# A change to a kernel

A Trainium2 kernel in Tile for eight cores. Each change is traced through the code before it is run; then its result is given, and at the end why.

## The inputs

From the reference program:

~~~python
D_MODEL = 1024
BATCH = 1
SEQ = 256
DEPTH = 2
D_FF = 2816
GDN_HEADS = 8
GDN_DK = 128
GDN_DV = 128
GDN_CONV = 4
CHUNK = 64
CNV_CH = 1024
CNV_K = 31
W_Q = GDN_HEADS * GDN_DK
W_K = GDN_HEADS * GDN_DK
W_V = GDN_HEADS * GDN_DV
W_Z = GDN_HEADS * GDN_DV
W_BETA = GDN_HEADS
W_A = GDN_HEADS
W_GLU = 2 * CNV_CH
W_GATE = 2 * D_MODEL
SPLITS = [int(s) for s in np.cumsum([W_Q + W_K + W_V, W_Z, W_BETA, W_A, W_GLU])]
P_IN = W_Q + W_K + W_V + W_Z + W_BETA + W_A + W_GLU + W_GATE
RMS_EPS = 1e-6
LN_EPS = 1e-5
kernel_name = "hybrid_gdn_conformer_macaron_sandwich"
_drawn_inputs = setup_float32
def setup_float32(seed: int = 0) -> dict:
    key = jax.random.key(0)
    ks = iter(jax.random.split(key, 40))
    def nrm(shape, scale):
        return jax.random.normal(next(ks), shape, jnp.float32) * scale
    def gain(shape):
        return 1.0 + 0.02 * jax.random.normal(next(ks), shape, jnp.float32)
    L = DEPTH
    inp = {}
    inp["x"] = nrm((BATCH, SEQ, D_MODEL), 1.0)
    inp["ffn1_norm_pre"] = gain((L, D_MODEL))
    inp["ffn1_norm_post"] = gain((L, D_MODEL))
    inp["ffn1_w_in"] = nrm((L, D_MODEL, 2 * D_FF), D_MODEL ** -0.5)
    inp["ffn1_w_out"] = nrm((L, D_FF, D_MODEL), D_FF ** -0.5)
    inp["mix_norm_pre"] = gain((L, D_MODEL))
    inp["mix_norm_post"] = gain((L, D_MODEL))
    inp["mix_w_in"] = nrm((L, D_MODEL, P_IN), D_MODEL ** -0.5)
    inp["gdn_conv_w"] = nrm((L, GDN_CONV, W_Q + W_K + W_V), GDN_CONV ** -0.5)
    inp["gdn_a_log"] = jnp.log(jax.random.uniform(next(ks), (L, GDN_HEADS), jnp.float32, 1.0, 16.0))
    dt = jnp.exp(jax.random.uniform(next(ks), (L, GDN_HEADS), jnp.float32, np.log(1e-3), np.log(1e-1)))
    inp["gdn_dt_bias"] = dt + jnp.log(-jnp.expm1(-dt))
    inp["gdn_norm_w"] = gain((L, GDN_DV))
    inp["gdn_w_o"] = nrm((L, GDN_HEADS * GDN_DV, D_MODEL), (GDN_HEADS * GDN_DV) ** -0.5)
    inp["cnv_pw1_b"] = nrm((L, W_GLU), 0.02)
    inp["cnv_dw_w"] = nrm((L, CNV_K, CNV_CH), CNV_K ** -0.5)
    inp["cnv_dw_b"] = nrm((L, CNV_CH), 0.02)
    inp["cnv_ln_g"] = gain((L, CNV_CH))
    inp["cnv_ln_b"] = nrm((L, CNV_CH), 0.02)
    inp["cnv_w_o"] = nrm((L, CNV_CH, D_MODEL), CNV_CH ** -0.5)
    inp["cnv_b_o"] = nrm((L, D_MODEL), 0.02)
    inp["mix_w_out"] = nrm((L, D_MODEL, D_MODEL), D_MODEL ** -0.5)
    inp["ffn2_norm_pre"] = gain((L, D_MODEL))
    inp["ffn2_norm_post"] = gain((L, D_MODEL))
    inp["ffn2_w_in"] = nrm((L, D_MODEL, 2 * D_FF), D_MODEL ** -0.5)
    inp["ffn2_w_out"] = nrm((L, D_FF, D_MODEL), D_FF ** -0.5)
    return inp
def setup_float32(seed=0):
    import zlib
    import numpy as np
    out = dict(_drawn_inputs(seed))
    spreads = {}
    factors = {'ffn1_norm_post': 3.46,
     'mix_norm_post': 2.728,
     'gdn_norm_w': 10.726,
     'cnv_pw1_b': 3.37,
     'cnv_ln_g': 24.252,
     'cnv_ln_b': 23.626,
     'ffn2_norm_pre': 4.155,
     'ffn2_norm_post': 16.931,
     'cnv_b_o': 17.458}
    for name, (base, spread) in spreads.items():
        noise = np.random.default_rng([zlib.crc32(name.encode()), seed]).standard_normal(out[name].shape)
        drawn = base * np.exp(spread * noise) if base else spread * noise
        out[name] = __import__('jax').numpy.asarray(drawn.astype(out[name].dtype))
    for name, factor in factors.items():
        out[name] = (out[name] * factor).astype(out[name].dtype)
    return out
def setup_inputs():
    return {k: jnp.asarray(v).astype(jnp.bfloat16) for k, v in setup_float32(0).items()}
~~~

## The kernel

This version passes the check below. Parts that the changes do not touch are left out, as marked.

~~~python
import numpy as np
import concourse.bass as bass
from concourse import mybir
F32 = mybir.dt.float32
BF = mybir.dt.bfloat16
I32 = mybir.dt.int32
AF = mybir.ActivationFunctionType
ALU = mybir.AluOpType
CORES = ("core_a", "core_b", "hbm")
GROUPS = [list(range(8))]
L = 2
NT = 128
T8 = NT // 8
BIG = 1.0e30
LN2 = 0.6931471805599453
RS_C = 0.5 * LN2 / 2.0 ** 23
RS_B = 0.5 * LN2 * (127.0 - 0.0430)
NEWT = 1.000165
EXP_SET = "exp_and_others"
def input_shard_spec():
    return {
        "ffn1_w_out": (None, CORES, None),
# ... lines 23 to 34 left out
def kernel(tc, ins, outs):
    from contextlib import ExitStack
    with ExitStack() as es:
        K(tc, ins, outs, es).run()
# ... lines 39 to 53 left out
    dims = dict(sizes)
# ... lines 55 to 71 left out
class Lazy:
    def __init__(self, vt, chain, ids, parts=None):
        self.vt, self.chain, self.ids = vt, chain, ids
        self.parts = parts or (0, vt.shape[0])
    def _with(self, step, ids, parts=None):
        return Lazy(self.vt, self.chain + [step], ids, parts or self.parts)
    def __getitem__(self, idx):
        tup = idx if isinstance(idx, tuple) else (idx,)
        n = [i if isinstance(i, (int, slice)) else slice(None) for i in tup]
        p0, p1 = self.parts
        a, b, _ = n[0].indices(p1 - p0)
        n[0] = slice(None)
        return self._with(("getitem", (idx,), {}), self.ids[tuple(n)], (p0 + a, p0 + b))
    def rearrange(self, pattern, **kw):
        return self._with(("rearrange", (pattern,), kw), _rearrange(self.ids, pattern, **kw))
    def unsqueeze(self, axis):
        return self._with(("unsqueeze", (axis,), {}), np.expand_dims(self.ids, axis))
    def bitcast(self, dt):
        return self._with(("bitcast", (dt,), {}), self.ids)
    def to_broadcast(self, shape):
        return self._with(("to_broadcast", (shape,), {}), np.broadcast_to(self.ids, [1] + list(shape[1:])))
    def resolve(self):
        x = self.vt.real()
        for name, a, kw in self.chain:
            x = x[a[0]] if name == "getitem" else getattr(x, name)(*a, **kw)
        return x
class VTile:
    def __init__(self, plan, pool, shape, dt, name, tag, bufs, psum):
        self.plan, self.pool, self.shape, self.dt = plan, pool, shape, dt
        self.name, self.tag, self.bufs, self.psum = name, tag, bufs, psum
        self.tile, self.log, self.users, self.left, self.pe = None, [], set(), 0, None
        self.base = np.arange(int(np.prod(shape[1:]))).reshape([1] + list(shape[1:]))
    def __getitem__(self, idx):
        return Lazy(self, [], self.base)[idx]
    def real(self):
        if self.tile is None:
            self.tile = self.pool.tile(self.shape, self.dt, name=self.name, tag=self.tag)
        return self.tile
class Op:
    def __init__(self, n, eng, emit, dur, lat):
        self.n, self.eng, self.emit, self.dur, self.lat = n, eng, emit, dur, lat
        self.pred, self.succ, self.tiles, self.extra = {}, [], set(), []
        self.prio = self.ready = self.start = self.end = self.bonus = 0.0
        self.move = self.cols = 0
        self.alts, self.lat0 = [], lat
        self.inst = None
class Engine:
    def __init__(self, plan, key, real):
        self.plan, self.key, self.real = plan, key, real
    def __getattr__(self, method):
        def call(*a, **kw):
            return self.plan.record(self.key, getattr(self.real, method), method, a, kw)
        return call
class Plan:
    def __init__(self, tc):
        self.tc, nc = tc, tc.nc
        self.ops = []
        self.bonus = 0.0
        self.tensor = Engine(self, "PE", nc.tensor)
        self.vector = Engine(self, "DVE", nc.vector)
        self.scalar = Engine(self, "ACT", nc.scalar)
        self.gpsimd = Engine(self, "POOL", nc.gpsimd)
        self.sync = Engine(self, "SP", nc.sync)
    def cost(self, key, method, w, r, kw):
        n = max([x.ids.size for x in w + r] or [1])
        psum = any(x.vt.psum for x in w + r)
        f32 = any(x.vt.dt == F32 for x in w + r)
        if key == "PE":
            n = w[0].ids.size
            if r[0].vt.dt == BF:
                return (30 if n == 1 else max(56, n)) / 2400.0, 0.2
            return (max(128, 2 * n) if method == "transpose" else max(256, 4 * n)) / 2400.0, 0.2
        if key == "ACT":
            aps = any(isinstance(kw.get(k), Lazy) for k in ("scale", "bias"))
            return (0.051 if psum else 0.093) + n * 0.83e-3 + (0.09 if aps else 0) + (0.09 if "accum_out" in kw else 0), 0.18
        if key == "DVE":
            return 0.065 + n * (1.04e-3 if psum or f32 else 0.52e-3), 0.14
        return 0.1 + n * 2.6e-3, 0.15
    def record(self, key, fn, method, a, kw):
        w = [kw[k] for k in ("out", "accum_out") if isinstance(kw.get(k), Lazy)]
        r = [x for k, x in kw.items() if k not in ("out", "accum_out") and isinstance(x, Lazy)]
        for i, x in enumerate(a):
            if isinstance(x, Lazy):
                (w if i == 0 and "out" not in kw else r).append(x)
        val = lambda x: x.resolve() if isinstance(x, Lazy) else x
        emit = lambda: fn(*[val(x) for x in a], **{k: val(x) for k, x in kw.items()})
        if "dma" in method:
            x = (w + r)[0]
            op = self.add(key, emit, 0.5 if key == "POOL" else 0.42, 2.0, w, r)
            op.move = x.ids.size * 128 * (2 if x.vt.dt == BF else 4) / 335e3
            return op
        dur, lat = self.cost(key, method, w, r, kw)
        op = self.add(key, emit, dur, lat, w, r)
        if key == "PE":
            op.cols = w[0].ids.size
        return op
    def add(self, key, emit, dur, lat, w, r):
        op = Op(len(self.ops), key, emit, dur, lat)
        op.bonus = self.bonus
        for x in r:
            self.touch(op, x, False)
        for x in w:
            self.touch(op, x, True)
        self.ops.append(op)
        return op
    def touch(self, op, x, write):
        vt = x.vt
        mask = np.zeros(vt.base.size, bool)
        mask[x.ids.ravel()] = True
        p0, p1 = x.parts
        for o, m, wr, a, b in vt.log:
# ... lines 183 to 195 left out
        vt.users.add(op)
    def mm(self, out, pairs, first=True, last=True):
        n = len(pairs)
        cyc = 1.0 if pairs[0][0].vt.dt == BF else 4.0
        k = np.mean([p[0].ids.shape[0] for p in pairs])
        def emit():
            o = out.resolve()
            for i, (a, b) in enumerate(pairs):
                r = self.tensor.real.matmul(o, a.resolve(), b.resolve(), start=(first and i == 0), stop=(last and i == n - 1))
            return r
        cols = out.ids.size
        op = self.add("PE", emit, n * max(64, cols * cyc) / 2400.0, 0.2, [out], [x for p in pairs for x in p])
        op.cols = n * cols * (1 if cyc == 1 else 4)
        op.ninst = n
        return op
    def copy(self, out, src, scale=None, bias=None):
        kw = dict(out=out, in_=src)
        akw, f = dict(kw), AF.Copy
        if bias is not None:
            akw["bias"], f = bias, AF.Identity
        if scale is not None:
            akw["scale"] = scale
        akw["func"] = f
        if scale is None and bias is None:
            method, vkw = "tensor_copy", kw
        else:
            one, op = (scale, ALU.mult) if scale is not None else (bias, ALU.add)
            two = bias if scale is not None else None
            method, vkw = "tensor_scalar", dict(out=out, in0=src, scalar1=one, scalar2=two, op0=op)
            if two is not None:
                vkw["op1"] = ALU.add
        op = self.record("DVE", getattr(self.tc.nc.vector, method), method, (), vkw)
        act = self.tc.nc.scalar.activation
        val = lambda x: x.resolve() if isinstance(x, Lazy) else x
        emit = lambda: act(**{k: val(x) for k, x in akw.items()})
        dur, lat = self.cost("ACT", "activation", [out], [src], akw)
        op.alts = [(op.eng, op.emit, op.dur, op.lat), ("ACT", emit, dur, lat)]
        return op
    def after(self, op, *others, lat=0.1):
        for o in others:
            op.pred[o] = max(op.pred.get(o, 0.0), lat)
            op.extra.append(o)
    TICK, ENTRY = 3.413, 3060
    def schedule(self):
        ops = self.ops
        for o in ops:
            o.wait = len(o.pred)
            for p, lat in o.pred.items():
                p.succ.append((o, lat))
        for o in reversed(ops):
            o.prio = o.dur + o.move + max([s.prio + lat for s, lat in o.succ] or [0.0])
        for o in ops:
            o.prio += o.bonus
# ... lines 249 to 254 left out
        free, pend, cols = {}, {}, {}
        def push(o):
            for e in [a[0] for a in o.alts] or [o.eng]:
                pend.setdefault(e, []).append(o)
        dma, win = 0.0, []
# ... lines 260 to 325 left out
    WARM = 4400
# ... lines 327 to 342 left out
    def emit(self):
        order = self.schedule()
        E = mybir.EngineType
        info = mybir.DependencyInfo(mybir.DependencyClass.Sync, mybir.DependencyReason.DATA)
        with self.tc.manual_schedule(engines={E.PE, E.Activation, E.DVE, E.SP}):
            for o in order:
                o.inst = o.emit()
                for p in o.extra:
                    self.tc.add_manual_dep(o.inst.ins, p.inst.ins.name, info, reason="gate")
class K:
    def __init__(self, tc, ins, outs, es):
        self.tc, self.rnc, self.ins, self.out = tc, tc.nc, ins, outs[0]
        self.nc = Plan(tc)
        self.cp = es.enter_context(tc.sbuf_pool(name="const", bufs=1))
        self.w1 = es.enter_context(tc.sbuf_pool(name="work1", bufs=1))
        self.wk = es.enter_context(tc.sbuf_pool(name="work", bufs=2))
        self.ps = es.enter_context(tc.psum_pool(name="ps", bufs=7))
        self.pw = es.enter_context(tc.psum_pool(name="pw", bufs=1))
        self.n = 0
    LEAD = 4.0
    def groups(self):
        for g in range(2):
            self.nc.bonus = self.LEAD if g == 0 else 0.0
            yield g
        self.nc.bonus = 0.0
    def const(self, shape, dt, name, tag=None):
        return VTile(self.nc, self.cp, shape, dt, name, tag or name, 1, False)
    def work(self, shape, dt, tag):
        self.n += 1
        two = tag[:-1] in ("W", "T", "Y", "fth", "fgu") or tag in ("send", "hid", "cq", "cg")
        return VTile(self.nc, self.wk if two else self.w1, shape, dt, f"{tag}_{self.n}", tag, 2 if two else 1, False)
    def psm(self, shape, dt=F32):
        self.n += 1
        return VTile(self.nc, self.ps, shape, dt, f"ps_{self.n}", "ps", 7, True)
    pmm = psm
    def rsq(self, x, shape, tag):
        xi = x.bitcast(I32)
        y2, y0, r = (self.work(shape, F32, tag + n) for n in ("_s", "_y", "_r"))
        self.nc.scalar.activation(y2[:], xi, AF.Exp, bias=self.rsb2[:], scale=-2.0 * RS_C)
        self.nc.scalar.activation(y0[:], xi, AF.Exp, bias=self.rsb[:], scale=-RS_C)
        self.nc.vector.scalar_tensor_tensor(r[:], x, -0.5 * NEWT, y2[:], op0=ALU.mult, op1=ALU.mult)
        self.nc.vector.scalar_tensor_tensor(r[:], r[:], 1.5 * NEWT, y0[:], op0=ALU.add, op1=ALU.mult)
        return r
    def exchange(self, dst, src, stream, **kw):
        def emit():
            d, x = dst.resolve(), src.resolve()
            with self.tc.collective(replica_groups=GROUPS, shared_outs=[d], sems=1, stream=stream) as cc:
                (recv,) = cc.sems
                inc = cc.remote_dma_broadcast_einops(d, x, remote_sem=recv, **kw)
                cc.wait_inc(recv, inc, acquire=[d])
        size = dst.ids.size * 128 * (2 if dst.vt.dt == BF else 4)
        op = self.nc.add("CC", emit, 0.4, 0.35, [dst], [src])
        op.move = size / 360e3
        return op
    def gather(self, dst, src, pattern, stream):
        return self.exchange(dst, src, stream, repeat=pattern)
    def alltoall(self, dst, src, pattern, stream):
        return self.exchange(dst, src, stream, rearrange=pattern)
    def load_x(self, g):
        t = self.const([128, 1024], BF, f"xtok{g}")
        self.nc.sync.dma_start(out=t[:], in_=self.ins["x"][0, g * NT:(g + 1) * NT, :])
        self.xtok.append(t)
    def load_own(self):
        self.xown = self.const([2 * T8, 1024], BF, "xown")
        for g in range(2):
            self.nc.gpsimd.dma_start(out=self.xown[g * T8:(g + 1) * T8, :],
                                     in_=self.ins["x"][0, bass.ds(self.pid_p * T8 + g * NT, T8), :])
    def load_pre(self):
        self.r0 = self.const([16, 128], BF, "rows0")
        self.nc.scalar.dma_start(out=self.r0[:], in_=self.ins["ffn1_norm_pre"][:, :].rearrange("l (m p) -> (l m) p", p=128))
    def load_taps(self):
        nc, ins = self.nc, self.ins
        self.r3 = self.const([62, 128], BF, "rows3")
        nc.gpsimd.dma_start(out=self.r3[:], in_=ins["cnv_dw_w"][:, :, :].rearrange("l t n -> (l t) n"))
        self.r2 = self.const([38, 128], BF, "rows2")
        self.r2_at = {}
        for i, n in enumerate(["cnv_dw_b", "cnv_ln_g", "cnv_ln_b", "cnv_b_o"]):
            nc.gpsimd.dma_start(out=self.r2[24 + 2 * i:26 + 2 * i, :], in_=ins[n][:, :])
            self.r2_at[n] = 24 + 2 * i
    def load_vectors(self):
        nc, ins, gp = self.nc, self.ins, self.nc.gpsimd
# ... lines 424 to 430 left out
        gp.dma_start(out=r2[36:38, :], in_=ins["gdn_norm_w"][:, :])
# ... lines 432 to 438 left out
        gp.dma_start(out=ad[:, 0, :], in_=ins["gdn_a_log"][:, :].rearrange("l o -> o l").to_broadcast([128, 2]))
        gp.dma_start(out=ad[:, 1, :], in_=ins["gdn_dt_bias"][:, :].rearrange("l o -> o l").to_broadcast([128, 2]))
        self.r1, self.ad = r1, ad
    def gated(self, gate, **kw):
        op = self.nc.sync.dma_start(**kw)
        if gate is not None:
            self.nc.after(op, gate)
        return op
# ... lines 447 to 451 left out
        src = ins[name + "_w_in"][l].rearrange("(k p) n -> p k n", p=128)
# ... lines 453 to 463 left out
        so = ins[name + "_w_out"][l]
# ... lines 465 to 469 left out
    def load_mix(self, l, gate=None):
        nc, ins = self.nc, self.ins
        w = self.const([128, 8, 8, 128], BF, f"w_mix_{l}")
        src = ins["mix_w_in"][l].rearrange("(k p) n -> p k n", p=128)
        ba = self.const([128, 8, 16], BF, f"w_ba_{l}")
        self.gated(gate, out=ba[:], in_=src[:, :, 4096:4112])
        wba = self.const([128, 8, 2], BF, f"w_bas_{l}")
# ... lines 477 to 479 left out
        for s in (0, 1, 2, 4, 5, 3, 6, 7):
            for k in range(0, 8, 2):
                self.gated(gate, out=w[:, s, k:k + 2], in_=src[:, k:k + 2, bass.ds(self.pid_s * 128 + offs[s], 128)]).move *= 2
        wo = []
        for n in ("cnv_w_o", "gdn_w_o"):
# ... lines 485 to 489 left out
        for c in range(0, 1024, 512):
            self.gated(gate, out=t[:, c:c + 512], in_=ins["mix_w_out"][l][:, c:c + 512])
        return w, wba, wo[0], wo[1], t
    def build_ident(self):
        nc, gp = self.nc, self.nc.gpsimd
        idf = self.const([128, 128], F32, "identf")
        gp.memset(idf[:], 0.0)
        gp.affine_select(idf[:], idf[:], pattern=[[-1, 128]], compare_op=ALU.not_equal, fill=1.0, base=0, channel_multiplier=1)
        self.idf = idf
        self.idb = self.const([128, 128], BF, "identb")
        gp.tensor_copy(self.idb[:], idf[:])
        self.rsb = self.const([128, 1], F32, "rsb")
        nc.vector.memset(self.rsb[:], RS_B)
        self.rsb2 = self.const([128, 1], F32, "rsb2")
        nc.vector.memset(self.rsb2[:], 2.0 * RS_B)
        p0 = self.psm([128, 16], BF)
        nc.tensor.transpose(p0[:], self.r0[:], self.idb[0:16, 0:16])
        self.pre0 = self.const([128, 16], F32, "pre0")
        nc.vector.tensor_copy(self.pre0[:], p0[:])
    def build_consts(self):
        nc, gp = self.nc, self.nc.gpsimd
        self.ones_mean = self.const([128, 128], BF, "ones_mean")
        gp.memset(self.ones_mean[:], 1.0 / 1024)
        self.ones_col = self.const([128, 1], BF, "ones_col")
        gp.memset(self.ones_col[:], 1.0)
        self.onesf = self.const([128, 128], F32, "onesf")
        gp.memset(self.onesf[:], 1.0)
        hi = 1.02233886718750e-3
        self.epsr = self.const([128, T8], BF, "epsr")
        gp.memset(self.epsr[:], (1024e-6 - hi) / 127)
        gp.memset(self.epsr[0:1, :], hi)
        self.triu = self.const([128, 128], F32, "triu")
        gp.affine_select(self.triu[:], self.onesf[:], pattern=[[1, 128]], compare_op=ALU.is_ge, fill=0.0, base=0, channel_multiplier=-1)
        zb = self.const([128, 128], BF, "zb")
        gp.memset(zb[:], 0.0)
        self.zb = zb
        self.big1 = self.const([128, 128], BF, "big1")
        gp.affine_select(self.big1[:], zb[:], pattern=[[-1, 128]], compare_op=ALU.is_gt, fill=BIG, base=0, channel_multiplier=1)
        self.big2 = self.const([128, 128], BF, "big2")
        gp.affine_select(self.big2[:], zb[:], pattern=[[1, 128]], compare_op=ALU.is_ge, fill=-BIG, base=0, channel_multiplier=-1)
        pj = self.const([128, 2, 128], I32, "pj")
        gp.iota(pj[:, 0, :], pattern=[[0, 128]], base=0, channel_multiplier=1)
        gp.iota(pj[:, 1, :], pattern=[[1, 128]], base=0, channel_multiplier=0)
        nc.vector.tensor_tensor(pj[:, 0, :], pj[:, 0, :], pj[:, 1, :], op=ALU.bitwise_xor)
        mk = self.const([128, 4, 128], BF, "masks")
        for i in range(4):
            nc.vector.tensor_scalar(mk[:, i, :], pj[:, 0, :], float(1 << max(0, 2 * i - 1)), -1.0, op0=ALU.is_ge, op1=ALU.mult)
        for i in range(3):
            nc.vector.tensor_tensor(mk[:, i, :], mk[:, i, :], mk[:, i + 1, :], op=ALU.subtract)
        self.masks = mk
    def build_vectors(self):
        nc, v = self.nc, self.nc.vector
        p1 = self.psm([128, 80], BF)
        nc.tensor.transpose(p1[:], self.r1[:], self.idb[0:80, 0:80])
        c1 = self.const([128, 5, 2, 8], F32, "cols1")
        v.tensor_copy(c1[:].rearrange("p a b c -> p (a b c)"), p1[:])
        for i in (0, 4):
            v.tensor_scalar(c1[:, i], c1[:, i], 0.5, None, op0=ALU.mult)
        self.nw = {n: c1[:, i] for i, n in enumerate(self.norm_names)}
        self.nw["ffn1_norm_pre"] = self.pre0[:].rearrange("p (l m) -> p l m", l=2)
        p2 = self.psm([128, 38], BF)
        nc.tensor.transpose(p2[:], self.r2[:], self.idb[0:38, 0:38])
        c2 = self.const([128, 38], F32, "cols2")
        v.tensor_copy(c2[:], p2[:])
        self.c2 = c2
        self.c2h = self.const([128, 38], F32, "cols2h")
# ... lines 556 to 559 left out
        p3 = self.psm([128, 62], BF)
        nc.tensor.transpose(p3[:], self.r3[:], self.idb[0:62, 0:62])
        self.c3 = self.const([128, 62], F32, "cols3")
        v.tensor_scalar(self.c3[:], p3[:], 0.5, None, op0=ALU.mult)
        self.dq = [self.const([128, 3, 4, 128], BF, f"dq{l}") for l in range(L)]
        self.dc = [self.const([128, 31, 128], BF, f"dc{l}") for l in range(L)]
        self.build_diag(0)
        adf = self.const([128, 2, 2], F32, "adf")
        v.tensor_copy(adf[:], self.ad[:])
        self.dtb = adf[:, 1, :]
        ea = self.const([128, 2], F32, "nega")
        nc.scalar.activation(ea[:], adf[:, 0, :], AF.Exp)
        v.tensor_scalar(ea[:], ea[:], -1.0, None, op0=ALU.mult)
        self.nega = ea
    def build_diag(self, l, later=None):
        v = self.nc.vector
        cq = self.c2[:, 0:24].rearrange("p (s l t) -> p s l t", s=3, l=2)
        for s in range(3):
            for t in range(4):
                op = v.tensor_scalar(self.dq[l][:, s, t, :], self.idb[:], cq[:, s, l, t:t + 1], None, op0=ALU.mult)
                if later:
                    op.pred[later] = 0.0
        for t in range(31):
            op = v.tensor_scalar(self.dc[l][:, t, :], self.idb[:], self.c3[:, 31 * l + t:31 * l + t + 1], None, op0=ALU.mult)
            if later:
                op.pred[later] = 0.0
    def col(self, name, l):
        a = self.r2_at[name] + l
        return self.c2[:, a:a + 1]
    def half(self, name, l):
        a = self.r2_at[name] + l
        return self.c2h[:, a:a + 1]
    def first(self, g):
        nc, v = self.nc, self.nc.vector
        xt = self.xtok[g]
        junk = self.work([128, 1024], BF, f"xc{g}")
        ss = self.work([128, 1], F32, f"ss{g}")
        if g == 0:
            nc.scalar.activation(junk[:], xt[:], AF.Square, accum_out=ss[:])
        else:
            v.scalar_tensor_tensor(junk[:], xt[:], 1.0, xt[:], op0=ALU.mult, op1=ALU.mult, accum_out=ss[:])
        v.tensor_scalar(ss[:], ss[:], 1.0 / 1024, 1e-6, op0=ALU.mult, op1=ALU.add)
        r = self.rsq(ss[:], [128, 1], f"n{g}")
        dr = self.work([128, 128], BF, f"W{g}")
        v.tensor_scalar(dr[:], self.idb[:], r[:], None, op0=ALU.mult)
        h = self.work([128, 8, 128], BF, f"xc{g}")
        for hm in range(2):
# ... lines 607 to 616 left out
    def own_x(self):
        nc, v = self.nc, self.nc.vector
        p = self.psm([128, 8, 2 * T8], BF)
        for m in range(8):
            nc.tensor.transpose(p[:, m, :], self.xown[:, m * 128:(m + 1) * 128], self.idb[0:2 * T8, 0:2 * T8])
        self.x = []
        for g in range(2):
            t = self.const([128, 8, T8], F32, f"x{g}")
            v.tensor_copy(t[:], p[:, :, g * T8:(g + 1) * T8])
            self.x.append(t)
    def ffn(self, h, w, wo, g, by_k=False):
        nc, v = self.nc, self.nc.vector
        hid = self.work([128, 3, NT], BF, "hid")
# ... lines 630 to 654 left out
    def evac_send(self, p):
        snd = self.work([128, 8, 8, T8], BF, "send")
        for m in range(0, 8, 2):
            o = snd[:, :, m:m + 2, :]
            i = p[m // 4][:, m % 4:m % 4 + 2, :].rearrange("p m (s t) -> p s m t", s=8)
            self.nc.copy(o, i, 0.5)
        return snd
    def boundary(self, snd, g, l, post, pre, lpre):
# ... lines 663 to 667 left out
        sq = self.work([128, 8, T8], BF, f"sq{g}")
        nc.scalar.activation(sq[:], pf[:], AF.Square)
        fw = self.work([128, 8, T8], F32, f"fw{g}")
        self.mark = v.tensor_tensor(fw[:], pf[:], self.nw[post][:, l, :].unsqueeze(2).to_broadcast([128, 8, T8]), op=ALU.mult)
        r = self.rms(sq, g)
        x = self.x[g]
        v.tensor_tensor(fw[:], fw[:], r[:].unsqueeze(1).to_broadcast([128, 8, T8]), op=ALU.mult)
        v.tensor_tensor(x[:], x[:], fw[:], op=ALU.add)
        if pre is None:
            return None
        sq = self.work([128, 8, T8], BF, f"sq{g}")
        nc.scalar.activation(sq[:], x[:], AF.Square)
        xw = self.work([128, 8, T8], F32, f"fw{g}")
        v.tensor_tensor(xw[:], x[:], self.nw[pre][:, lpre, :].unsqueeze(2).to_broadcast([128, 8, T8]), op=ALU.mult)
        r = self.rms(sq, g)
        h = self.work([128, 8, T8], BF, f"hs{g}")
        v.tensor_tensor(h[:], xw[:], r[:].unsqueeze(1).to_broadcast([128, 8, T8]), op=ALU.mult)
        ev = self.work([128, 8, 8 * T8], BF, f"xc{g}")
        self.gather(ev[:], h[:].rearrange("p m t -> p (m t)"), "R p f -> S p R f", f"s{g}")
        e = ev[:].rearrange("p r (m t) -> p r m t", m=8)
        return [e[:, :, m, :] for m in range(8)]
    def rms(self, sq, g):
        nc, v = self.nc, self.nc.vector
        ps = self.psm([128, T8])
        nc.mm(ps[:], [(self.ones_mean[:], self.epsr[:])] + [(self.ones_mean[:], sq[:, m, :]) for m in range(8)])
        return self.rsq(ps[:], [128, T8], f"nb{g}")
    def mix_alloc(self, l):
        v = self.nc.vector
        cq = self.work([128, 3, 3 + 2 * NT], BF, "cq")
        self.nc.gpsimd.memset(cq[:, :, 0:3], 0.0)
        cg = self.work([128, 30 + 2 * NT], BF, "cg")
        self.nc.gpsimd.memset(cg[:, 0:30], 0.0)
        return dict(l=l, cq=cq, cg=cg)
    def mix_decay(self, st, h, wba, g):
        nc, v, l = self.nc, self.nc.vector, st["l"]
        p2 = self.psm([2, 128])
        nc.mm(p2[:], [(wba[:, k, :], h[k]) for k in range(8)])
        ba = self.work([2, 128], F32, f"ba{g}")
        nc.copy(ba[:], p2[:])
        p = self.psm([128, 2])
        nc.tensor.transpose(p[:], ba[:], self.idf[0:2, 0:2])
        th = self.work([128, 1], F32, f"bth{g}")
        nc.scalar.activation(th[:], p[:, 0:1], AF.Tanh, scale=0.5)
        beta = self.work([128, 1], F32, f"beta{g}")
        v.tensor_scalar(beta[:], th[:], 1.0, 0.5, op0=ALU.add, op1=ALU.mult)
        y = self.work([128, 6], F32, f"dy{g}")
        e = self.work([128, 3], F32, f"de{g}")
        v.tensor_scalar(y[:, 0:1], p[:, 1:2], self.dtb[:, l:l + 1], None, op0=ALU.add)
        v.scalar_tensor_tensor(y[:, 1:2], y[:, 0:1], -1.0, y[:, 0:1], op0=ALU.mult, op1=ALU.min)
        nc.scalar.activation(e[:, 0:1], y[:, 1:2], AF.Exp)
        v.tensor_scalar(y[:, 3:4], e[:, 0:1], LN2, 0.0298, op0=ALU.mult, op1=ALU.add)
        v.tensor_scalar(y[:, 2:3], e[:, 0:1], 1.0, None, op0=ALU.add)
        nc.scalar.activation(e[:, 1:2], y[:, 3:4], AF.Exp, scale=-1.0)
        v.scalar_tensor_tensor(y[:, 4:5], e[:, 1:2], y[:, 2:3], y[:, 3:4], op0=ALU.mult, op1=ALU.add)
        nc.scalar.activation(e[:, 2:3], y[:, 4:5], AF.Exp, bias=1.0, scale=-1.0)
        v.scalar_tensor_tensor(y[:, 5:6], e[:, 2:3], y[:, 2:3], y[:, 4:5], op0=ALU.mult, op1=ALU.add)
        gc = self.work([128, 1], F32, f"gc{g}")
        v.scalar_tensor_tensor(gc[:], y[:, 0:1], 0.0, y[:, 5:6], op0=ALU.max, op1=ALU.add)
        v.tensor_scalar(gc[:], gc[:], -2.0, self.nega[:, l:l + 1], op0=ALU.add, op1=ALU.mult)
        pc = self.psm([128, 2])
        nc.tensor.matmul(pc[:, 0:1], self.triu[:], gc[:], start=True, stop=True)
        nc.tensor.matmul(pc[:, 1:2], self.onesf[:], gc[:], start=True, stop=True)
        gcol = self.work([128, 3], F32, f"gcol{g}")
        v.tensor_copy(gcol[:, 0:1], pc[:, 0:1])
        v.tensor_scalar(gcol[:, 1:2], pc[:, 0:1], -1.0, None, op0=ALU.mult)
        v.tensor_copy(gcol[:, 2:3], pc[:, 1:2])
        pg = self.psm([128, 128])
        nc.tensor.matmul(pg[:], gc[:].to_broadcast([128, 128]), self.triu[:], start=True, stop=True)
        df = self.work([128, 2, 128], F32, f"df{g}")
        v.scalar_tensor_tensor(df[:, 0, :], pg[:], gcol[:, 0:1], self.big1[:], op0=ALU.subtract, op1=ALU.add)
        v.scalar_tensor_tensor(df[:, 1, :], pg[:], gcol[:, 0:1], self.big2[:], op0=ALU.subtract, op1=ALU.add)
        dec = self.work([128, 2, 128], BF, f"dec{g}")
        nc.scalar.activation(dec[:, 0, :], df[:, 0, :], AF.Exp, scale=-1.0)
        nc.scalar.activation(dec[:, 1, :], df[:, 1, :], AF.Exp)
        eg = self.work([128, 2], F32, f"eg{g}")
        nc.scalar.activation(eg[:, 0:1], gcol[:, 0:1], AF.Exp)
        nc.scalar.activation(eg[:, 1:2], gcol[:, 1:2], AF.Exp, bias=gcol[:, 2:3])
        st[g, "beta"], st[g, "dec"], st[g, "eg"] = beta, dec, eg
    def proj(self, p, w, s, h):
        self.nc.mm(p, [(w[:, s, k, :], h[k]) for k in range(8)])
    def mix_qkv(self, st, h, w, g):
        nc, v, l = self.nc, self.nc.vector, st["l"]
        seg = (1, 0, 2)
        cq = st["cq"]
        qkv = self.work([128, 3, NT], BF, f"qkv{g}")
        for lo, hi in ((0, 1), (1, 3)):
            p = self.pmm([128, hi - lo, NT])
            for i in range(lo, hi):
                self.proj(p[:, i - lo, :], w, seg[i], h)
                x = cq[:, i, 3 + g * NT:3 + (g + 1) * NT]
                nc.copy(x, p[:, i - lo, :])
            p = self.pmm([128, hi - lo, NT])
            for i in range(lo, hi):
                nc.mm(p[:, i - lo, :], [(self.dq[l][:, seg[i], t, :], cq[:, i, g * NT + t:g * NT + t + NT]) for t in range(4)])
            th = self.work([128, hi - lo, NT], F32, f"qth{g}{lo}")
            nc.scalar.activation(th[:], p[:], AF.Tanh, scale=0.5)
            v.scalar_tensor_tensor(qkv[:, lo:hi, :], th[:], 1.0, p[:], op0=ALU.add, op1=ALU.mult)
        st[g, "qkv"] = qkv
    def mix_glu(self, st, h, w, g):
        nc, v, l = self.nc, self.nc.vector, st["l"]
        p = self.pmm([128, 2, NT])
        self.proj(p[:, 1, :], w, 5, h)
        self.proj(p[:, 0, :], w, 4, h)
        tg = self.work([128, NT], F32, f"gth{g}")
        nc.scalar.activation(tg[:], p[:, 1, :], AF.Tanh, bias=self.col("pw_g", l), scale=0.5)
        ga = self.work([128, NT], F32, f"gla{g}")
        nc.copy(ga[:], p[:, 0, :], bias=self.col("pw_a", l))
        cg = st["cg"]
        v.scalar_tensor_tensor(cg[:, 30 + g * NT:30 + (g + 1) * NT], tg[:], 1.0, ga[:], op0=ALU.add, op1=ALU.mult)
        pc = self.psm([128, NT])
        for t0 in range(0, 31, 4):
            nc.mm(pc[:], [(self.dc[l][:, t, :], cg[:, g * NT + t:g * NT + t + NT]) for t in range(t0, min(31, t0 + 4))],
                  t0 == 0, t0 == 28)
        hc = self.work([128, NT], F32, f"hc{g}")
        nc.copy(hc[:], pc[:], bias=self.col("cnv_dw_b", l))
        pt = self.psm([128, NT])
        nc.tensor.transpose(pt[:], hc[:], self.idf[:])
        ht = self.work([128, NT], F32, f"ht{g}")
        st2 = self.work([128, 2], F32, f"lnst{g}")
        junk = self.work([128, NT], BF, f"lnj{g}")
        nc.scalar.activation(ht[:], pt[:], AF.Identity, accum_out=st2[:, 0:1])
        nc.scalar.activation(junk[:], pt[:], AF.Square, accum_out=st2[:, 1:2])
        sall = self.work([128, 8, 2], F32, f"lnall{g}")
        self.gather(sall[:], st2[:], "R p f -> S p R f", f"c{g}")
        mv = self.work([128, 4], F32, f"lnmv{g}")
        v.tensor_reduce(mv[:, 0:2], sall[:].rearrange("p r f -> p f r"), axis=mybir.AxisListType.X, op=ALU.add)
        v.tensor_scalar(mv[:, 0:2], mv[:, 0:2], 1.0 / 1024, None, op0=ALU.mult)
        v.tensor_tensor(mv[:, 2:3], mv[:, 0:1], mv[:, 0:1], op=ALU.mult)
        xe = self.work([128, 1], F32, f"lnxe{g}")
        v.tensor_tensor(xe[:], mv[:, 1:2], mv[:, 2:3], op=ALU.subtract)
        v.tensor_scalar(xe[:], xe[:], 0.0, 1e-5, op0=ALU.max, op1=ALU.add)
        r = self.rsq(xe[:], [128, 1], f"ln{g}")
        yt = self.work([128, NT], BF, f"yt{g}")
        v.tensor_scalar(yt[:], ht[:], mv[:, 0:1], r[:], op0=ALU.subtract, op1=ALU.mult)
        pt = self.psm([128, NT], BF)
        nc.tensor.transpose(pt[:], yt[:], self.idb[:])
        cs = self.work([128, NT], BF, f"cs{g}")
        ya = self.work([128, NT], F32, f"lny{g}")
        nc.copy(ya[:], pt[:], self.col("cnv_ln_g", l), self.col("cnv_ln_b", l))
        tg = self.work([128, NT], F32, f"gth{g}")
        nc.scalar.activation(tg[:], pt[:], AF.Tanh, bias=self.half("cnv_ln_b", l), scale=self.half("cnv_ln_g", l))
        v.scalar_tensor_tensor(cs[:], tg[:], 1.0, ya[:], op0=ALU.add, op1=ALU.mult)
        ec = self.work([128, 8, NT], BF, f"ec{g}")
        self.gather(ec[:], cs[:], "R p f -> S p R f", f"c{g}")
        st[g, "ec"] = ec
    def mix_gates(self, st, h, w, g):
        nc, v, l = self.nc, self.nc.vector, st["l"]
        p = self.pmm([128, 3, NT])
        self.proj(p[:, 0, :], w, 3, h)
# ... lines 817 to 819 left out
        th = self.work([128, 3, NT], F32, f"zth{g}")
        nc.scalar.activation(th[:], p[:], AF.Tanh, scale=0.5)
        v.scalar_tensor_tensor(zt[:], th[:, 0, :], 1.0, p[:, 0, :], op0=ALU.add, op1=ALU.mult)
        pz = self.psm([128, NT], BF)
        nc.tensor.transpose(pz[:], zt[:], self.idb[:])
        z = self.work([128, NT], BF, f"z{g}")
        nc.copy(z[:], pz[:])
        nc.gpsimd.tensor_scalar(th[:, 2, :], th[:, 2, :], 1.0, 0.5, op0=ALU.add, op1=ALU.mult)
        st[g, "z"], st[g, "ga"] = z, th
    def nilpotent(self, A, T, W, g):
        nc, v = self.nc, self.nc.vector
        pn = self.psm([128, 2, 128])
        nc.tensor.matmul(pn[:, 0, :], W[:], A, start=True, stop=True)
        nc.tensor.matmul(pn[:, 1, :], A, W[:], start=True, stop=True)
        N = self.work([128, 2, 128], BF, f"N{g}")
        for i in range(2):
            nc.copy(N[:, i, :], pn[:, i, :])
        pe = self.psm([128, 128])
        nc.tensor.matmul(pe[:], N[:, 0, :], N[:, 1, :], start=True, stop=True)
        E = self.work([128, 128], BF, f"E{g}")
        v.tensor_tensor(E[:], self.idb[:], pe[:], op=ALU.add)
        return N, E
    def mix_solve(self, st, g):
        nc, v = self.nc, self.nc.vector
        qkv, beta, dec, eg = (st[g, n] for n in ("qkv", "beta", "dec", "eg"))
        k, q, vv = qkv[:, 0, :], qkv[:, 1, :], qkv[:, 2, :]
        sq = self.work([128, 2, NT], BF, f"qsq{g}")
        v.tensor_tensor(sq[:, 1, :], k, k, op=ALU.mult)
        v.tensor_tensor(sq[:, 0, :], q, q, op=ALU.mult)
        pa = self.psm([128, 130])
        nc.tensor.matmul(pa[:, 0:128], k, k, start=True, stop=True)
        nc.tensor.matmul(pa[:, 129:130], sq[:, 1, :], self.ones_col[:], start=True, stop=True)
        pb = self.psm([128, 130])
        nc.tensor.matmul(pb[:, 129:130], sq[:, 0, :], self.ones_col[:], start=True, stop=True)
        nc.tensor.matmul(pb[:, 0:128], k, q, start=True, stop=True)
        cs = self.work([128, 6], F32, f"gcs{g}")
        sk = self.work([128, 1], F32, f"sk{g}")
        v.tensor_scalar(sk[:], pa[:, 129:130], 4e-6, None, op0=ALU.add)
        v.reciprocal(cs[:, 4:5], sk[:])
        v.tensor_tensor(cs[:, 0:1], cs[:, 4:5], beta[:], op=ALU.mult)
        A = self.work([128, 128], BF, f"A{g}")
        v.scalar_tensor_tensor(A[:], pa[:, 0:128], cs[:, 0:1], dec[:, 0, :], op0=ALU.mult, op1=ALU.mult)
        Ao = self.work([128, 4, 128], BF, f"Ao{g}")
        v.tensor_tensor(Ao[:, 0, :], A[:], self.masks[:, 0, :], op=ALU.mult)
        pz = self.psm([128, 128])
        nc.tensor.matmul(pz[:], Ao[:, 0, :], self.idb[:], start=True, stop=True)
        T = self.work([128, 128], BF, f"T{g}")
        v.tensor_tensor(T[:], self.idb[:], Ao[:, 0, :], op=ALU.add)
        W = self.work([128, 128], BF, f"W{g}")
        v.tensor_tensor(W[:], self.idb[:], pz[:], op=ALU.add)
        v.tensor_tensor(Ao[:, 1:4, :], A[:].unsqueeze(1).to_broadcast([128, 3, 128]), self.masks[:, 1:4, :], op=ALU.mult)
        for i in (1, 2):
            N, E = self.nilpotent(Ao[:, i, :], T, W, g)
            pq = self.psm([128, 128])
            nc.mm(pq[:], [(self.idb[:], T[:]), (N[:, 1, :], T[:])])
            Q = self.work([128, 128], BF, f"Q{g}")
            nc.copy(Q[:], pq[:])
            pw = self.psm([128, 2, 128])
            nc.tensor.matmul(pw[:, 0, :], E[:], Q[:], start=True, stop=True)
            nc.tensor.matmul(pw[:, 1, :], Q[:], E[:], start=True, stop=True)
            T = self.work([128, 128], BF, f"T{g}")
            nc.copy(T[:], pw[:, 0, :])
            W = self.work([128, 128], BF, f"W{g}")
            self.solved = nc.copy(W[:], pw[:, 1, :])
        st[g, "solve"] = Ao, T, W
        rk = self.rsq(sk[:], [128, 1], f"rk{g}")
        v.scalar_tensor_tensor(cs[:, 1:2], rk[:], 0.5, beta[:], op0=ALU.mult, op1=ALU.mult)
        v.tensor_tensor(cs[:, 2:3], cs[:, 0:1], eg[:, 0:1], op=ALU.mult)
        v.tensor_scalar(cs[:, 2:3], cs[:, 2:3], -1.0, None, op0=ALU.mult)
        v.tensor_scalar(cs[:, 3:4], pb[:, 129:130], 4e-6, 128.0 * 1e-6, op0=ALU.add, op1=ALU.mult)
        qk = self.work([128, 128], BF, f"qk{g}")
        v.tensor_tensor(qk[:], pb[:, 0:128], dec[:, 1, :], op=ALU.mult)
        pt = self.psm([128, 2, 128], BF)
# ... lines 893 to 901 left out
    def mix_out(self, st, g, wcv, wgd, wmo):
        nc, v, l = self.nc, self.nc.vector, st["l"]
        qk, vb, cs, qkv, eg = (st[g, n] for n in ("qk", "vb", "cs", "qkv", "eg"))
        Ao, T, W = st[g, "solve"]
        if g == 1:
            S = st["S"]
# ... lines 908 to 916 left out
        N, E = self.nilpotent(Ao[:, 3, :], T, W, g)
# ... lines 918 to 929 left out
        if g == 0:
            pS = self.psm([128, 128])
            nc.tensor.matmul(pS[:], st["kd"][:], vn[:], start=True, stop=True)
            S = self.work([128, 128], BF, "S")
# ... lines 934 to 941 left out
        junk = self.work([128, 128], BF, f"oj{g}")
        so = self.work([128, 1], F32, f"so{g}")
# ... lines 944 to 948 left out
        pt = self.psm([128, 128], BF)
# ... lines 950 to 959 left out
        pa = self.psm([128, NT])
# ... lines 961 to 982 left out
    def run(self):
# ... lines 984 to 989 left out
        wz = self.cp.tile([128, 128], BF, name="warm")
        wp = self.pw.tile([128, 128], F32, name="warm_ps")
# ... lines 992 to 1034 left out
~~~

## The check

Each version is built for the chip and then run in the instruction-level simulator with its race detector on. The run must end, and the outputs must be finite and agree with the reference within bounds. A version can fail by a data race, a semaphore race, a deadlock, NaN or inf, wrong values, a read of memory that it has not written, or a refusal by the build. The simulator fills memory that was never written with NaN and refuses most reads of bytes that still belong to an earlier tile. Tile gives a tile its slot at its first write; tiles of one tag take their slots in the order in which the code first writes them, while other ready work may be reordered; a deadlock over slots is found when the kernel is built.

## Change 1, to the kernel above

~~~diff
--- before.py
+++ after.py
@@ -142,10 +142,11 @@
                 return (30 if n == 1 else max(56, n)) / 2400.0, 0.2
             return (max(128, 2 * n) if method == "transpose" else max(256, 4 * n)) / 2400.0, 0.2
         if key == "ACT":
-            aps = any(isinstance(kw.get(k), Lazy) for k in ("scale", "bias"))
-            return (0.051 if psum else 0.093) + n * 0.83e-3 + (0.09 if aps else 0) + (0.09 if "accum_out" in kw else 0), 0.18
+            aps = sum(isinstance(kw.get(k), Lazy) for k in ("scale", "bias"))
+            return (0.051 if psum else 0.093) + n * 0.83e-3 + 0.09 * aps + (0.09 if "accum_out" in kw else 0), 0.18
         if key == "DVE":
-            return 0.065 + n * (1.04e-3 if psum or f32 else 0.52e-3), 0.14
+            aps = sum(isinstance(kw.get(k), Lazy) for k in ("scalar", "scalar1", "scalar2"))
+            return 0.065 + 0.06 * aps + n * (1.04e-3 if psum or f32 else 0.52e-3), 0.14
         return 0.1 + n * 2.6e-3, 0.15
     def record(self, key, fn, method, a, kw):
         w = [kw[k] for k in ("out", "accum_out") if isinstance(kw.get(k), Lazy)]
@@ -225,10 +226,15 @@
             if two is not None:
                 vkw["op1"] = ALU.add
         op = self.record("DVE", getattr(self.tc.nc.vector, method), method, (), vkw)
+        return self.alt_act(op, [out], [src], akw)
+    def square(self, out, src):
+        op = self.vector.tensor_tensor(out, src, src, op=ALU.mult)
+        return self.alt_act(op, [out], [src], dict(out=out, in_=src, func=AF.Square))
+    def alt_act(self, op, w, r, akw):
         act = self.tc.nc.scalar.activation
         val = lambda x: x.resolve() if isinstance(x, Lazy) else x
         emit = lambda: act(**{k: val(x) for k, x in akw.items()})
-        dur, lat = self.cost("ACT", "activation", [out], [src], akw)
+        dur, lat = self.cost("ACT", "activation", w, r, akw)
         op.alts = [(op.eng, op.emit, op.dur, op.lat), ("ACT", emit, dur, lat)]
         return op
     def after(self, op, *others, lat=0.1):
@@ -512,6 +518,8 @@
         gp.memset(self.ones_mean[:], 1.0 / 1024)
         self.ones_col = self.const([128, 1], BF, "ones_col")
         gp.memset(self.ones_col[:], 1.0)
+        self.ones4 = self.const([128, 128], BF, "ones4")
+        gp.memset(self.ones4[:], 4.0 / 1024)
         self.onesf = self.const([128, 128], F32, "onesf")
         gp.memset(self.onesf[:], 1.0)
         hi = 1.02233886718750e-3
@@ -571,6 +579,8 @@
         nc.scalar.activation(ea[:], adf[:, 0, :], AF.Exp)
         v.tensor_scalar(ea[:], ea[:], -1.0, None, op0=ALU.mult)
         self.nega = ea
+        self.nega4 = self.const([128, 2], F32, "nega4")
+        v.tensor_scalar(self.nega4[:], ea[:], -4.0, None, op0=ALU.mult)
     def build_diag(self, l, later=None):
         v = self.nc.vector
         cq = self.c2[:, 0:24].rearrange("p (s l t) -> p s l t", s=3, l=2)
@@ -700,48 +710,43 @@
         return dict(l=l, cq=cq, cg=cg)
     def mix_decay(self, st, h, wba, g):
         nc, v, l = self.nc, self.nc.vector, st["l"]
-        p2 = self.psm([2, 128])
-        nc.mm(p2[:], [(wba[:, k, :], h[k]) for k in range(8)])
-        ba = self.work([2, 128], F32, f"ba{g}")
-        nc.copy(ba[:], p2[:])
         p = self.psm([128, 2])
-        nc.tensor.transpose(p[:], ba[:], self.idf[0:2, 0:2])
+        nc.mm(p[:], [(h[k], wba[:, k, :]) for k in range(8)])
         th = self.work([128, 1], F32, f"bth{g}")
         nc.scalar.activation(th[:], p[:, 0:1], AF.Tanh, scale=0.5)
         beta = self.work([128, 1], F32, f"beta{g}")
         v.tensor_scalar(beta[:], th[:], 1.0, 0.5, op0=ALU.add, op1=ALU.mult)
-        y = self.work([128, 6], F32, f"dy{g}")
-        e = self.work([128, 3], F32, f"de{g}")
+        y = self.work([128, 7], F32, f"dy{g}")
+        e = self.work([128, 2], F32, f"de{g}")
         v.tensor_scalar(y[:, 0:1], p[:, 1:2], self.dtb[:, l:l + 1], None, op0=ALU.add)
         v.scalar_tensor_tensor(y[:, 1:2], y[:, 0:1], -1.0, y[:, 0:1], op0=ALU.mult, op1=ALU.min)
         nc.scalar.activation(e[:, 0:1], y[:, 1:2], AF.Exp)
         v.tensor_scalar(y[:, 3:4], e[:, 0:1], LN2, 0.0298, op0=ALU.mult, op1=ALU.add)
+        nc.scalar.activation(e[:, 1:2], y[:, 3:4], AF.Exp, scale=-1.0)
         v.tensor_scalar(y[:, 2:3], e[:, 0:1], 1.0, None, op0=ALU.add)
-        nc.scalar.activation(e[:, 1:2], y[:, 3:4], AF.Exp, scale=-1.0)
-        v.scalar_tensor_tensor(y[:, 4:5], e[:, 1:2], y[:, 2:3], y[:, 3:4], op0=ALU.mult, op1=ALU.add)
-        nc.scalar.activation(e[:, 2:3], y[:, 4:5], AF.Exp, bias=1.0, scale=-1.0)
-        v.scalar_tensor_tensor(y[:, 5:6], e[:, 2:3], y[:, 2:3], y[:, 4:5], op0=ALU.mult, op1=ALU.add)
+        v.scalar_tensor_tensor(y[:, 4:5], y[:, 0:1], 0.0, y[:, 3:4], op0=ALU.max, op1=ALU.add)
+        v.tensor_scalar(y[:, 4:5], y[:, 4:5], 2.0, self.nega[:, l:l + 1], op0=ALU.add, op1=ALU.mult)
+        v.tensor_scalar(y[:, 5:6], e[:, 1:2], y[:, 2:3], 1.0, op0=ALU.mult, op1=ALU.add)
+        v.reciprocal(y[:, 6:7], y[:, 5:6])
         gc = self.work([128, 1], F32, f"gc{g}")
-        v.scalar_tensor_tensor(gc[:], y[:, 0:1], 0.0, y[:, 5:6], op0=ALU.max, op1=ALU.add)
-        v.tensor_scalar(gc[:], gc[:], -2.0, self.nega[:, l:l + 1], op0=ALU.add, op1=ALU.mult)
+        v.scalar_tensor_tensor(gc[:], y[:, 6:7], self.nega4[:, l:l + 1], y[:, 4:5], op0=ALU.mult, op1=ALU.add)
         pc = self.psm([128, 2])
         nc.tensor.matmul(pc[:, 0:1], self.triu[:], gc[:], start=True, stop=True)
         nc.tensor.matmul(pc[:, 1:2], self.onesf[:], gc[:], start=True, stop=True)
         gcol = self.work([128, 3], F32, f"gcol{g}")
         v.tensor_copy(gcol[:, 0:1], pc[:, 0:1])
-        v.tensor_scalar(gcol[:, 1:2], pc[:, 0:1], -1.0, None, op0=ALU.mult)
-        v.tensor_copy(gcol[:, 2:3], pc[:, 1:2])
-        pg = self.psm([128, 128])
-        nc.tensor.matmul(pg[:], gc[:].to_broadcast([128, 128]), self.triu[:], start=True, stop=True)
-        df = self.work([128, 2, 128], F32, f"df{g}")
-        v.scalar_tensor_tensor(df[:, 0, :], pg[:], gcol[:, 0:1], self.big1[:], op0=ALU.subtract, op1=ALU.add)
-        v.scalar_tensor_tensor(df[:, 1, :], pg[:], gcol[:, 0:1], self.big2[:], op0=ALU.subtract, op1=ALU.add)
+        v.tensor_scalar(gcol[:, 2:3], pc[:, 0:1], -1.0, None, op0=ALU.mult)
+        v.tensor_copy(gcol[:, 1:2], pc[:, 1:2])
         dec = self.work([128, 2, 128], BF, f"dec{g}")
-        nc.scalar.activation(dec[:, 0, :], df[:, 0, :], AF.Exp, scale=-1.0)
-        nc.scalar.activation(dec[:, 1, :], df[:, 1, :], AF.Exp)
+        gcb = gc[:].to_broadcast([128, 128])
+        for i, big in enumerate((self.big1, self.big2)):
+            pg = self.psm([128, 128])
+            nc.mm(pg[:], [(gcb, self.triu[:])], True, False)
+            nc.mm(pg[:], [(self.idb[:], big[:])], False, True)
+            nc.scalar.activation(dec[:, i, :], pg[:], AF.Exp, bias=gcol[:, 2 * i:2 * i + 1], scale=2.0 * i - 1.0)
         eg = self.work([128, 2], F32, f"eg{g}")
         nc.scalar.activation(eg[:, 0:1], gcol[:, 0:1], AF.Exp)
-        nc.scalar.activation(eg[:, 1:2], gcol[:, 1:2], AF.Exp, bias=gcol[:, 2:3])
+        nc.scalar.activation(eg[:, 1:2], gcol[:, 2:3], AF.Exp, bias=gcol[:, 1:2])
         st[g, "beta"], st[g, "dec"], st[g, "eg"] = beta, dec, eg
     def proj(self, p, w, s, h):
         self.nc.mm(p, [(w[:, s, k, :], h[k]) for k in range(8)])
@@ -786,19 +791,20 @@
         st2 = self.work([128, 2], F32, f"lnst{g}")
         junk = self.work([128, NT], BF, f"lnj{g}")
         nc.scalar.activation(ht[:], pt[:], AF.Identity, accum_out=st2[:, 0:1])
-        nc.scalar.activation(junk[:], pt[:], AF.Square, accum_out=st2[:, 1:2])
-        sall = self.work([128, 8, 2], F32, f"lnall{g}")
-        self.gather(sall[:], st2[:], "R p f -> S p R f", f"c{g}")
+        nc.scalar.activation(junk[:], pt[:], AF.Square, scale=2.0 ** -5, accum_out=st2[:, 1:2])
+        sall = self.work([128, 9, 2], F32, f"lnall{g}")
+        nc.gpsimd.memset(sall[:, 8, 0:1], 0.0)
+        nc.gpsimd.memset(sall[:, 8, 1:2], 1e-5)
+        self.gather(sall[:, 0:8, :], st2[:], "R p f -> S p R f", f"c{g}")
         mv = self.work([128, 4], F32, f"lnmv{g}")
         v.tensor_reduce(mv[:, 0:2], sall[:].rearrange("p r f -> p f r"), axis=mybir.AxisListType.X, op=ALU.add)
-        v.tensor_scalar(mv[:, 0:2], mv[:, 0:2], 1.0 / 1024, None, op0=ALU.mult)
-        v.tensor_tensor(mv[:, 2:3], mv[:, 0:1], mv[:, 0:1], op=ALU.mult)
+        v.scalar_tensor_tensor(mv[:, 2:3], mv[:, 0:1], -(2.0 ** -20), mv[:, 0:1], op0=ALU.mult, op1=ALU.mult)
         xe = self.work([128, 1], F32, f"lnxe{g}")
-        v.tensor_tensor(xe[:], mv[:, 1:2], mv[:, 2:3], op=ALU.subtract)
-        v.tensor_scalar(xe[:], xe[:], 0.0, 1e-5, op0=ALU.max, op1=ALU.add)
+        v.tensor_scalar(xe[:], mv[:, 1:2], mv[:, 2:3], 1e-5, op0=ALU.add, op1=ALU.max)
+        v.tensor_scalar(mv[:, 3:4], mv[:, 0:1], 2.0 ** -10, None, op0=ALU.mult)
         r = self.rsq(xe[:], [128, 1], f"ln{g}")
         yt = self.work([128, NT], BF, f"yt{g}")
-        v.tensor_scalar(yt[:], ht[:], mv[:, 0:1], r[:], op0=ALU.subtract, op1=ALU.mult)
+        v.tensor_scalar(yt[:], ht[:], mv[:, 3:4], r[:], op0=ALU.subtract, op1=ALU.mult)
         pt = self.psm([128, NT], BF)
         nc.tensor.transpose(pt[:], yt[:], self.idb[:])
         cs = self.work([128, NT], BF, f"cs{g}")
@@ -844,18 +850,18 @@
         qkv, beta, dec, eg = (st[g, n] for n in ("qkv", "beta", "dec", "eg"))
         k, q, vv = qkv[:, 0, :], qkv[:, 1, :], qkv[:, 2, :]
         sq = self.work([128, 2, NT], BF, f"qsq{g}")
-        v.tensor_tensor(sq[:, 1, :], k, k, op=ALU.mult)
-        v.tensor_tensor(sq[:, 0, :], q, q, op=ALU.mult)
+        nc.square(sq[:, 1, :], k)
+        nc.square(sq[:, 0, :], q)
         pa = self.psm([128, 130])
         nc.tensor.matmul(pa[:, 0:128], k, k, start=True, stop=True)
-        nc.tensor.matmul(pa[:, 129:130], sq[:, 1, :], self.ones_col[:], start=True, stop=True)
+        nc.mm(pa[:, 129:130], [(self.ones4[:], self.epsr[:, 0:1]), (sq[:, 1, :], self.ones_col[:])])
         pb = self.psm([128, 130])
         nc.tensor.matmul(pb[:, 129:130], sq[:, 0, :], self.ones_col[:], start=True, stop=True)
         nc.tensor.matmul(pb[:, 0:128], k, q, start=True, stop=True)
         cs = self.work([128, 6], F32, f"gcs{g}")
         sk = self.work([128, 1], F32, f"sk{g}")
-        v.tensor_scalar(sk[:], pa[:, 129:130], 4e-6, None, op0=ALU.add)
-        v.reciprocal(cs[:, 4:5], sk[:])
+        v.reciprocal(cs[:, 4:5], pa[:, 129:130])
+        nc.copy(sk[:], pa[:, 129:130])
         v.tensor_tensor(cs[:, 0:1], cs[:, 4:5], beta[:], op=ALU.mult)
         A = self.work([128, 128], BF, f"A{g}")
         v.scalar_tensor_tensor(A[:], pa[:, 0:128], cs[:, 0:1], dec[:, 0, :], op0=ALU.mult, op1=ALU.mult)
~~~

### Trace

1. The hunks, in order.
- `cost`: counts pointer operands, which changes modelled durations and so emission order.
- `copy` split into `alt_act`, plus a new `square`: an ACT alternative for a DVE product.
- `ones4`: a [128,128] BF const, written by Pool.
- `nega4`: a [128,2] F32 const.
- `mix_decay`: drops `p2`, `ba` and a transpose. `h[k]` becomes stationary, `y` is 7 wide, `e` is 2 wide, the softplus formula changes, `gcol` columns are permuted, `df` is removed, and there are two `pg` banks.
- `mix_glu`: `sall` becomes [128,9,2] with a constant row 8; the mean and variance are rearranged.
- `mix_solve`: `nc.square`, epsilon through the PE, and `sk` copied from PSUM.

2. Does `cost` break anything besides time? `kw.get(...)` receives a dict in every call: `record` passes `kw`, `alt_act` passes `akw`. Many vector calls pass scalars positionally, so those are not counted; that only affects modelled durations and what the schedule takes from them. The ordering code is partly left out in `schedule`, and no slot claim can be formed from it. Data edges still come from `touch` and from Tile.

3. Does `square` record correctly? `self.vector.tensor_tensor(out, src, src, op=...)` enters `record` with `a=(out, src, src)`. Index 0 goes to `w`, the other two go to `r`, and an Op returns. `alt_act` uses `AF.Square` with `out`, `in_` and `func`, which ACT can read and write in SBUF. Both DVE inputs are the same slice, so they share a start quadrant. `sq[:, 1, :]` and `sq[:, 0, :]` are still written before their matmuls by `touch`.

4. Who writes the constants? `gp.memset(self.ones4[:], 4.0 / 1024)` stands in `build_consts` beside `epsr` and `masks`; `masks` is needed by the same `mix_solve`. `nega4` follows the negation of `ea`, so it holds −4·(−exp(a_log)) = −4·nega. Its DVE read of `ea` follows the in-place write through the dependency. Space: 256 B plus 8 B are added, while `df` (1024 B per g) and `ba` (512 B per g) go. No shortage arises.

5. `mix_decay`, the first product: `nc.mm(p[:], [(h[k], wba[:, k, :]) for k in range(8)])`. Contraction is over 128 partitions, the stationary operand has 128 columns, the moving one 2, and the output is [128,2]. After `boundary`, `h[k]` is `e[:, :, m, :]`, that is [128,8,16] with steps 128 and 1. For k=0, 4 and 7 its flattened index is r·16+t, the token order that the old moving operand gave. So p[t,0] and p[t,1] equal the transposed old `ba`.

6. Is a three-dimensional stationary access pattern legal? The Trainium skill's SBUF page says that an operand takes its partitions from dim 0 and carries further element steps in a 4-D layout. Dim 0 steps one row here, and both later dims stay inside it. The element step is small. Whether the builder compares ranks of the stationary operand is not shown; this remains a residual risk, not a fault that any line establishes.

7. The softplus, by numbers. Let u=exp(−|x|), s=`y[:,2:3]`=1+u, a=`y[:,3:4]`=LN2·u+0.0298. The new lines give y4=(max(x,0)+a+2)·nega, y5=s·exp(−a)+1, and gc=nega·(max+a+2−4/y5). The Halley step for log s is a+2(s·e^−a−1)/(s·e^−a+1), which equals a+2−4/y5. The signs agree.

8. Is one step accurate enough? The worst start error is near 0.03, and the cubic remainder is about 0.03³/12, or 2e-6. Times a decay rate of at most 16 over 128 tokens this is about 5e-3 in an exponent, small beside the BF rounding of `dec`. The denominator y5 stays near 3 or less and above 1, so the reciprocal is finite. Columns 0 to 6 of `y` are each written before being read, and `e[:, 1:2]` is within width 2.

9. `gcol` permuted: column 0 is the cumulative sum c, column 1 the total, column 2 is −c. Trip i=0 uses `bias=gcol[:, 0:1]`, scale −1: exp(c_i−c_j−big1). Trip i=1 uses `gcol[:, 2:3]`, scale +1: exp(c_j+big2−c_i). Both match the old `df` expressions. `eg[:, 1:2]` is exp(−c+total), as before. `gcol` is not stored in `st`, so no other reader sees the permutation.

10. The `pg` groups: each trip takes its own `psm`, a full bank. The first `mm` is F32 with start, stop false. The second is BF with `first=False`, so it adds where the bits are set; both cover all 128 partitions and columns. The identity gives big[i,j] in place, since 0·1e30 is 0. Could another group clear the bits in between? Only a start in that bank could, and the two live tiles do not share a bank. Both write the same bytes, so `touch` sees them, and PE matmuls complete in program order. Masked entries give Exp(−1e30), which is zero; live entries add exactly 0. F32 then BF inputs both accumulate in FP32 PSUM.

11. `mix_glu` arithmetic: `scale=2.0 ** -5` squares to x²/1024, so the accumulated column is E[x²] after the eight rows, plus 1e-5 from row 8. Column 0 gets +0. Then `mv[:, 2:3]` is −sum²·2^−20, or −mean². `xe`=max(E+1e-5−mean², 1e-5), equal to the old max(var,0)+1e-5. `mv[:, 3:4]` is written as the mean before `yt` reads it.

12. Does the gather into `sall[:, 0:8, :]` mis-address or race? Each partition row is 18 F32 values, or 72 B. Rank 0 lands at bytes 0 to 7, rank 4 at 32 to 39, rank 7 at 56 to 63; the memsets write 64 to 71. No byte overlaps, and `tensor_reduce` reads all nine rows, so it depends on the memsets and the gather alike.

13. Slot reuse: tag `lnall{g}` has one buffer and is used in both layers. May the layer 1 collective write before layer 0's reduce finished, now that Pool memsets can be the first write? Layer 0's reduce feeds `xe`, `yt`, `cs` and the second gather, whose data reaches every core and all later boundaries. Each sender's layer 1 `st2` descends from that, so the remote write follows the old read. Locally, the memset writes the new tile, whose slot Tile grants after release.

14. `pa` in `mix_solve`: `nc.mm(pa[:, 129:130], [(ones4, epsr[:, 0:1]), (sq, ones_col)])` issues both matmuls inside one emit, so the k·k start cannot fall between them. The start of either group clears bits, not data, and the k·k group is a single matmul. `epsr` sums to 1024e-6; times 4/1024 it is 4e-6, the old addend. Shapes [128,128] by [128,1] fit one column.

15. `v.reciprocal(cs[:, 4:5], pa[:, 129:130])` and `nc.copy(sk[:], pa[:, 129:130])` may run on DVE and ACT against one bank. Tile serializes same-bank pairs of two engines within a tensor. Each DVE instruction has one PSUM tensor input. `sk` is written before `rsq(sk[:])`.

16. Weighing: no step ends in a fault. The riskiest new access is the partial-tile gather beside the Pool memset, closed by `sall[:, 0:8, :]` being disjoint from row 8 and by the reduce that covers both. The rank of `h[k]` as stationary operand is the remaining doubt, followed by emission order shifted by the new costs. The forecast is that the version passes.

Verdict before the run: it passes the check (chance of passing: 77 in 100).

### Result

The version was refused by the build.

~~~text
AssertionError: matmul: the stationary operand (lhsT) lowers to [[1024, 128], [128, 8], [1, 16]], which must be a [K, M] pattern with exactly one free dimension (got 3 dims including the partition dim); slice or rearrange lhsT so its free dims merge (the compiler back end: "RHS AP can only have one free dimension")
~~~

## Trying a fix

The build wants a stationary operand with one free dimension and got `[[1024, 128], [128, 8], [1, 16]]`. In `boundary`, `e[:, :, m, :]` views `ev`, whose partition row is 1024 elements: 8 ranks at step 128, each with 16 tokens at step 1. As 16 is not 128, those dims cannot merge. The old product passed this `h[k]` as the moving operand. The change's line `nc.mm(p[:], [(h[k], wba[:, k, :]) for k in range(8)])` made it stationary, and step 6 left that only as a doubt. A repair has to keep `h[k]` moving or make its free dims merge into one. Restoring `p2`, `ba` and the transpose does so without a further copy of 1024 columns or a new gather layout. The other new stationary operands, `gcb`, `self.idb`, `self.ones4` and `sq[:, 1, :]`, each have one free dimension.

~~~diff
--- before.py
+++ after.py
@@ -711,6 +711,10 @@
     def mix_decay(self, st, h, wba, g):
         nc, v, l = self.nc, self.nc.vector, st["l"]
+        p2 = self.psm([2, 128])
+        nc.mm(p2[:], [(wba[:, k, :], h[k]) for k in range(8)])
+        ba = self.work([2, 128], F32, f"ba{g}")
+        nc.copy(ba[:], p2[:])
         p = self.psm([128, 2])
-        nc.mm(p[:], [(h[k], wba[:, k, :]) for k in range(8)])
+        nc.tensor.transpose(p[:], ba[:], self.idf[0:2, 0:2])
         th = self.work([128, 1], F32, f"bth{g}")
         nc.scalar.activation(th[:], p[:, 0:1], AF.Tanh, scale=0.5)
~~~

`wba[:, k, :]` has one free dimension of 2, and the moving `h[k]` was accepted in the passing kernel, so the message should go. `ba` returns 512 bytes per group, less than the 1024 that `df` gave up per group. What the refusal may have hidden is the F32 and BF pair in one `pg` group, the gather into part of `sall`, and the shifted emission order. None shows a fault in the printed lines, so a pass is likelier than not. Chance of passing: 75 in 100.

The patched version passed the check.

The run confirms that the refused operand was the fault and that the other hunks, kept together, pass; no run tested any of them alone, and the patched version was not run on a chip. The patch cures the fault for the check. It gives up one part of the change: `p2`, `ba`, the copy and the transpose are back in `mix_decay`. Of the operands that the try calls new, `gcb` and `sq[:, 1, :]` were stationary in the same products before the change. In the printed lines `proj` also takes `h[k]`, but as the moving operand, so nothing there needs mending.

## Why change 1 failed

The rule that decides the case comes from the message: lhsT must be a [K, M] pattern whose free dimensions merge into one. The SBUF page of the Trainium skill gives the general 4-D layout of an operand, which is wider than what this builder accepts as lhsT. Before the change `wba[:, k, :]` was stationary, and the moving operand is not refused with two free dimensions.

On a chip. The build refuses this version, so no program exists and nothing reaches a chip.

The trace in hindsight. Step 6 went wrong. It asked the right question, "Is a three-dimensional stationary access pattern legal?", and had the steps 128 and 1 from step 5. It then answered from the general layout for engine operands, which does not settle what the builder accepts as lhsT, and left the matter as "a residual risk". Step 16 carried it as "the remaining doubt" and still forecast a pass.

The printed code offered a warning: in the lines shown, the kernel passed `h[k]` only as the moving operand, in `mix_decay` and `proj`, and paid for `p2`, `ba` and a transpose to turn the [2, 128] result. The one-free-dimension rule itself is not printed before the message.

Step 8 also went wrong in one comparison: an error of 5e-3 in the exponent changes `dec` by about 0.5 percent, while rounding to BF changes a value by at most about 0.4 percent, so that bound is not small beside the rounding. The bound did not decide this case, and the patched version keeps the formula and passes. Step 13's slot argument also concerns lines that the patched version keeps.

To carry over. When a change swaps the operands of a matmul, write out the new stationary operand's step and count per dimension and check that its free dimensions merge into one; a strided slice accepted as the moving operand need not be accepted as lhsT.
